# A change to a kernel

A Trainium2 kernel in Tile. Each change is traced through the code before it is run; then its result is given, and at the end why.

## The inputs

From the reference program:

~~~python
D_MODEL = 1024
BATCH = 1
SEQ = 256
DEPTH = 2
N_BRANCH = 4
BRANCH_W = D_MODEL // 4
POOL_WINDOWS = (2, 4, 8, 16)
POOL_GW = BRANCH_W // len(POOL_WINDOWS)
CONV_W = 3
DA_HEADS = 4
DA_HEAD_DIM = BRANCH_W // (2 * DA_HEADS)
DA_V_DIM = 2 * DA_HEAD_DIM
ROPE_THETA = 10000.0
Q_BLOCK = 128
SG_CHUNK = 128
SG_GROUPS = 4
SG_GW = BRANCH_W // SG_GROUPS
N_GROUPS = 4
EXPERTS_PER_GROUP = 4
N_EXPERTS = N_GROUPS * EXPERTS_PER_GROUP
TOP_K = 2
EXPERT_HIDDEN = 256
IN_COLS = BRANCH_W + 3 * BRANCH_W + 3 * BRANCH_W + 2 * BRANCH_W + N_BRANCH * D_MODEL
LN_EPS = 1e-5
NEG_INF = -1e30
DEEPNORM_ALPHA = (2 * DEPTH) ** 0.25
DEEPNORM_BETA = (8 * DEPTH) ** -0.25
kernel_name = 'hybrid_gated_pool_conv_diffattn_sgmlp_hmoe'
_drawn_inputs = setup_inputs
def setup_inputs(seed: int = 0) -> dict:
    key = jax.random.key(seed)
    ks = jax.random.split(key, 32)
    f32 = jnp.float32
    L = DEPTH
    def nrm(k, shape, scale):
        return jax.random.normal(k, shape, f32) * scale
    return {
        'x': nrm(ks[0], (BATCH, SEQ, D_MODEL), 1.0),
        'w_in': nrm(ks[1], (L, D_MODEL, IN_COLS), D_MODEL ** -0.5),
        'pool_w': nrm(ks[2], (L, len(POOL_WINDOWS), POOL_GW, POOL_GW), POOL_GW ** -0.5),
        'pool_scale': 1.0 + nrm(ks[3], (L, BRANCH_W), 0.02),
        'conv_w': nrm(ks[4], (L, CONV_W, BRANCH_W), CONV_W ** -0.5),
        'lam_q1': nrm(ks[5], (L, DA_HEAD_DIM), 0.1),
        'lam_k1': nrm(ks[6], (L, DA_HEAD_DIM), 0.1),
        'lam_q2': nrm(ks[7], (L, DA_HEAD_DIM), 0.1),
        'lam_k2': nrm(ks[8], (L, DA_HEAD_DIM), 0.1),
        'subln_g': 1.0 + nrm(ks[9], (L, DA_V_DIM), 0.02),
        'sg_ln_g': 1.0 + nrm(ks[10], (L, BRANCH_W), 0.02),
        'sg_ln_b': nrm(ks[11], (L, BRANCH_W), 0.02),
        'sg_w': nrm(ks[12], (L, SG_GROUPS, SG_CHUNK, SG_CHUNK), SG_CHUNK ** -0.5),
        'sg_b': 1.0 + nrm(ks[13], (L, SG_GROUPS, SG_CHUNK), 0.02),
        'w_branch': nrm(ks[14], (L, N_BRANCH, BRANCH_W, D_MODEL), BRANCH_W ** -0.5),
        'w_o': nrm(ks[15], (L, D_MODEL, D_MODEL), D_MODEL ** -0.5 * DEEPNORM_BETA),
        'ln1_g': 1.0 + nrm(ks[16], (L, D_MODEL), 0.02),
        'ln1_b': nrm(ks[17], (L, D_MODEL), 0.02),
        'w_rg': nrm(ks[18], (L, D_MODEL, N_GROUPS), D_MODEL ** -0.5),
        'b_rg': nrm(ks[19], (L, N_GROUPS), 0.01),
        'w_re': nrm(ks[20], (L, N_GROUPS, D_MODEL, EXPERTS_PER_GROUP), D_MODEL ** -0.5),
        'b_re': nrm(ks[21], (L, N_GROUPS, EXPERTS_PER_GROUP), 0.01),
        'w_gate': nrm(ks[22], (L, N_EXPERTS, D_MODEL, EXPERT_HIDDEN), D_MODEL ** -0.5),
        'w_up': nrm(ks[23], (L, N_EXPERTS, D_MODEL, EXPERT_HIDDEN), D_MODEL ** -0.5),
        'w_down': nrm(ks[24], (L, N_EXPERTS, EXPERT_HIDDEN, D_MODEL), EXPERT_HIDDEN ** -0.5 * DEEPNORM_BETA),
        'ln2_g': 1.0 + nrm(ks[25], (L, D_MODEL), 0.02),
        'ln2_b': nrm(ks[26], (L, D_MODEL), 0.02),
    }
def setup_inputs(seed=0):
    import zlib
    import numpy as np
    out = dict(_drawn_inputs(seed))
    spreads = {}
    factors = {'pool_scale': 8.0,
     'lam_q1': 3.562,
     'lam_k1': 3.184,
     'lam_q2': 3.397,
     'lam_k2': 6.155,
     'subln_g': 7.321,
     'sg_ln_g': 31.405,
     'sg_ln_b': 29.984,
     'sg_b': 21.436,
     'b_rg': 6.313,
     'b_re': 25.624}
    for name, (base, spread) in spreads.items():
        noise = np.random.default_rng([zlib.crc32(name.encode()), seed]).standard_normal(out[name].shape)
        drawn = base * np.exp(spread * noise) if base else spread * noise
        out[name] = __import__('jax').numpy.asarray(drawn.astype(out[name].dtype))
    for name, factor in factors.items():
        out[name] = (out[name] * factor).astype(out[name].dtype)
    return out
~~~

## The kernel

This version passes the check below. Parts that the changes do not touch are left out, as marked.

~~~python
import math
from contextlib import ExitStack, nullcontext
import numpy as np
import concourse.bass as bass
import concourse.tile as tile
from concourse import mybir
from concourse._compat import with_exitstack
F32 = mybir.dt.float32
F32R = mybir.dt.float32r
BF16 = mybir.dt.bfloat16
I32 = mybir.dt.int32
AF = mybir.ActivationFunctionType
OP = mybir.AluOpType
AX = mybir.AxisListType
L = 2
S = 256
D = 1024
P = 128
KD = D // P
ALPHA = (2 * L) ** 0.25
EPS = 1e-5
NU = 81
SCALE = 32 ** -0.5
RAW = 4
SPL = 8
CAP = 64
NE = 16
NP = NE // 2
CYCLE = RAW + SPL
FIRST = CYCLE + 3
WARM = 10
FIRST_E = 33
C_COS, C_SIN, C_RC, C_IOTA, C_PERM, C_ID, C_REV, C_15 = 0, 256, 512, 544, 800, 928, 1056, 1060
C_N = 1076
W_PS, W_CW, W_SB, W_R, W_WS, W_PW, W_G1, W_B1 = 0, 2, 8, 12, 172, 684, 940, 948
W_N = 956
B_SUB, B_SG, B_SBB, B_R, B_LAM = 0, 256, 512, 768, 788
B_N = 916
def unit_names():
    n = [("p", c) for c in ("u", "vv", "v", "q", "k", "pool", "gb", "gc", "h")]
    for half in range(2):
        for bi, br in enumerate((0, 1, 3, 2)):
            n += [("t", br, half, 0), ("t", br, half, 1)]
            if bi % 2 == 0:
                n.append(("b", br, {0: 1, 3: 2}[br], half))
    n += [("o", kh, half) for kh in range(2) for half in range(2)]
    n += [("g", e, kh) if kh < 2 else ("d", e) for e in range(NE) for kh in range(3)]
    return n
@with_exitstack
def trunk(ctx: ExitStack, tc: tile.TileContext, x, xT, wu, rows, brow, lnp, cst, ut, out):
    nc = tc.nc
    V, A, G, T = nc.vector, nc.scalar, nc.gpsimd, nc.tensor
    dp = ctx.enter_context(tc.tile_pool(name="dp", bufs=1, space=bass.MemoryType.DRAM))
    x2d = dp.tile([P, 2, D], F32, name="x2d")
    cp = ctx.enter_context(tc.tile_pool(name="cp", bufs=1))
    raw_p = ctx.enter_context(tc.tile_pool(name="raw", bufs=RAW))
    sp_p = ctx.enter_context(tc.tile_pool(name="sp", bufs=SPL))
    mp = ctx.enter_context(tc.tile_pool(name="mp", bufs=1))
    big = ctx.enter_context(tc.tile_pool(name="big", bufs=1))
    sm = ctx.enter_context(tc.tile_pool(name="sm", bufs=2))
    ps_mm = ctx.enter_context(tc.tile_pool(name="ps_mm", bufs=4, space=bass.MemoryType.PSUM))
    ps_dn = ctx.enter_context(tc.tile_pool(name="ps_dn", bufs=2, space=bass.MemoryType.PSUM))
    ps_sm = ctx.enter_context(tc.tile_pool(name="ps_sm", bufs=2, space=bass.MemoryType.PSUM))
    uid = [0]
    def nm(s):
        uid[0] += 1
        return f"{s}{uid[0]}"
    def f32(ap):
        return ap.bitcast(F32)
    def split(src, hi, lo, eng=V):
        A.copy(hi, src)
        eng.tensor_tensor(lo, src, f32(hi), op=OP.subtract)
    def psum():
        return ps_mm.tile([P, 512], F32, tag="mm", name=nm("mm"))
    def psumd():
        return ps_dn.tile([P, 512], F32, tag="dn", name=nm("dn"))
    def psum2():
        return [psumd(), psumd()]
    def psums():
        return ps_sm.tile([P, 512], F32, tag="sm", name=nm("ps"))
    class Unit:
        def __init__(self, l, i, pieces=1, raw=None):
            self.raw = raw if raw is not None else raw_p.tile([P, 2048], F32, tag="raw", name=nm("raw"))
            for q in range(pieces):
                c = slice(q * 2048 // pieces, (q + 1) * 2048 // pieces)
                self.load = nc.sync.dma_start(self.raw[:, c], wu[l * NU + i][:, c])
            self.parts = {}
            self.pool = (0, 1) if l > 0 and i < 3 else (1,) if 3 <= i < 9 else ()
        def quarter(self, q):
            if q % 2 == 0:
                hl = sp_p.tile([P, 2, 1024], F32R, tag="sp", name=nm("sp"))
                self.parts[q // 2] = (hl[:, 0], hl[:, 1])
            c = slice(q % 2 * 512, q % 2 * 512 + 512)
            split(self.raw[:, q * 512:(q + 1) * 512], *(h[:, c] for h in self.parts[q // 2]))
        def half(self, q, eng=None):
            if q not in self.parts:
                eng = eng or (G if q in self.pool else V)
                hl = sp_p.tile([P, 2, 1024], F32R, tag="sp", name=nm("sp"))
                hi, lo = hl[:, 0], hl[:, 1]
                split(self.raw[:, q * 1024:(q + 1) * 1024], hi, lo, eng)
                self.parts[q] = (hi, lo)
            return self.parts[q]
        def views(self, q, k):
            w = 1024 // k
            hi, lo = self.half(q)
            return [(hi[:, i * w:(i + 1) * w], lo[:, i * w:(i + 1) * w]) for i in range(k)]
    def begin():
        xr = raw_p.tile([P, 2048], F32, tag="raw", name=nm("xr"))
        thi = big.tile([P, KD, S], F32R, tag="thi", name=nm("thi"))
        tlo = big.tile([P, KD, S], F32R, tag="tlo", name=nm("tlo"))
        u = Unit(0, 0, 0)
        for q in range(4):
            c = slice(q * 512, (q + 1) * 512)
            k = slice(q * 2, q * 2 + 2)
            nc.sync.dma_start(xr[:, c], xT[:, c])
            nc.sync.dma_start(u.raw[:, c], wu[0][:, c])
# ... lines 117 to 119 left out
    warm = mp.tile([P, 512], BF16, tag="T16b", name="warm")
    G.memset(warm, 0.0)
    pw_ = psumd()
    for _ in range(WARM):
        T.matmul(pw_, warm[:, :P], warm, start=True, stop=True)
    u_, *first = begin()
    early = [u_, Unit(0, 1, 2), Unit(0, 2), Unit(0, 3)]
    cs = cp.tile([P, C_N], F32, name="cs")
    utb = cp.tile([P, 2, P], BF16, name="utb")
# ... lines 129 to 131 left out
    oneb = cp.tile([P, P], BF16, name="oneb")
    G.memset(oneb, 1.0)
    onef = cp.tile([P, P], F32, name="onef")
# ... lines 135 to 142 left out
    identb = cp.tile([P, P], BF16, name="identb")
    G.tensor_copy(identb, ident)
    maskb = utb[:, 1, :]
    idr = cp.tile([P, P], F32R, name="idr")
    G.tensor_copy(idr, ident)
    def rstd_of(var, n, tag):
        v = sm.tile([P, n], F32, tag=tag + "v", name=nm("v"))
        V.tensor_scalar(v, var, EPS, None, op0=OP.add)
        y = sm.tile([P, n], F32, tag=tag + "y", name=nm("y"))
        V.tensor_scalar(y.bitcast(I32), v.bitcast(I32), -0.5, 1597463007.0, op0=OP.mult, op1=OP.add)
        hv = sm.tile([P, n], F32, tag=tag + "hv", name=nm("hv"))
        V.tensor_scalar(hv, v, -0.5, None, op0=OP.mult)
        for _ in range(3):
            a = sm.tile([P, n], F32, tag=tag + "a", name=nm("a"))
            if n == 1:
                V.scalar_tensor_tensor(a, y, hv[:, 0:1], y, op0=OP.mult, op1=OP.mult)
            else:
                V.tensor_tensor(a, y, y, op=OP.mult)
                V.tensor_tensor(a, a, hv, op=OP.mult)
            y2 = sm.tile([P, n], F32, tag=tag + "y2", name=nm("y2"))
            V.scalar_tensor_tensor(y2, a, 1.5, y, op0=OP.add, op1=OP.mult)
            y = y2
        return y
    def three(ps, pairs, first=True, last=True):
        n = len(pairs) * 3
        i = 0
        for ah, al, bh, bl in pairs:
            for a, b in ((ah, bh), (al, bh), (ah, bl)):
                T.matmul(ps, a, b, start=(first and i == 0), stop=(last and i == n - 1))
                i += 1
    def stats(src, tag, w):
        st = sm.tile([P, len(src), 6], F32, tag=tag + "st", name=nm("st"))
        for i, s_ in enumerate(src):
            V.bn_stats(st[:, i, :], s_)
        mv = sm.tile([P, 2], F32, tag=tag + "mv", name=nm("mv"))
        V.bn_aggr(mv, st)
        return mv, rstd_of(mv[:, 1:2], 1, tag)
    def manual():
        return tc.manual_schedule(engines={mybir.EngineType.PE, mybir.EngineType.Activation, mybir.EngineType.DVE})
    HS = [slice(0, 512), slice(512, 1024)]
    def load_norm(l, i):
        r = []
        for j in range(2):
            r.append(mp.tile([P, D], F32, tag="gate", bufs=2, name=nm("lnp")))
            nc.sync.dma_start(r[j], lnp[l, i + j].partition_broadcast(P))
        return r
    def residual(x1, t, half, ps):
        V.scalar_tensor_tensor(x1[:, t, HS[half]], x1[:, t, HS[half]], ALPHA, ps, op0=OP.mult, op1=OP.add)
    def tr4(src, t, half):
        tp = psums()
        for k in range(4):
            T.transpose(tp[:, k * P:(k + 1) * P], src[:, t, (half * 4 + k) * P:(half * 4 + k + 1) * P], ident)
        return tp.rearrange("p (k c) -> p k c", k=4)
    def row_to_channels(src, dst, t, half):
        A.copy(dst[:, half * 4:half * 4 + 4, t * P:(t + 1) * P], tr4(src, t, half))
    def row_to_parts(src, hi, lo, t, half):
        d = (slice(None), slice(half * 4, half * 4 + 4), slice(t * P, (t + 1) * P))
        split(tr4(src, t, half), hi[d], lo[d])
    class Norm:
        def __init__(self, st, mv=None):
            t_ = lambda s_, w=1: sm.tile([P, w], F32, tag="ln" + s_, name=nm("n" + s_))
            self.mv = mv
            if mv is None:
                self.mv = t_("mv", 2)
                V.bn_aggr(self.mv, st)
            self.v, self.y, self.hv, self.nmu, self.a = t_("v"), t_("y"), t_("hv"), t_("nmu"), t_("a")
            V.tensor_scalar(self.v, self.mv[:, 1:2], EPS, None, op0=OP.add)
            V.tensor_scalar(self.y.bitcast(I32), self.v.bitcast(I32), -0.5, 1597463007.0, op0=OP.mult, op1=OP.add)
            V.tensor_scalar(self.hv, self.v, -0.5, None, op0=OP.mult)
            if mv is None:
                V.tensor_scalar(self.nmu, self.mv[:, 0:1], -1.0, None, op0=OP.mult)
        def newton(self):
            V.scalar_tensor_tensor(self.a, self.y, self.hv[:, 0:1], self.y, op0=OP.mult, op1=OP.mult)
            V.scalar_tensor_tensor(self.y, self.a, 1.5, self.y, op0=OP.add, op1=OP.mult)
        def all(self):
            for _ in range(3):
                self.newton()
        def offset(self):
            self.nmr = sm.tile([P, 1], F32, tag="lnnmr", name=nm("nmr"))
            V.tensor_tensor(self.nmr, self.nmu, self.y, op=OP.mult)
        def scale(self, xs, g, src):
            return V.scalar_tensor_tensor(xs, src, self.mv[:, 0:1], g, op0=OP.subtract, op1=OP.mult)
        def shift(self, xs, b):
            return V.scalar_tensor_tensor(xs, xs, self.y[:, 0:1], b, op0=OP.mult, op1=OP.add)
    class Router:
        def __init__(self, nrm, sw, lg, t):
            self.nrm, self.sw, self.lg, self.t = nrm, sw, lg, t
        def new(self, s_, shape, dt=F32):
            return sm.tile([P] + shape, dt, tag="r" + s_, name=nm("r" + s_))
        def first(self, s_, src, w):
            m = self.new("m" + s_, [w])
            V.tensor_reduce(m, src, axis=AX.X, op=OP.max)
            yield
            c = self.new("c" + s_, [w, 4])
            V.tensor_tensor(c, src, m[:, :, None].to_broadcast([P, w, 4]), op=OP.is_equal)
            yield
            V.tensor_tensor(c, c, rev[:, None, :].to_broadcast([P, w, 4]), op=OP.mult)
# ... lines 240 to 267 left out
        def both(self):
            self.sel = self.new("sel", [16], BF16)
            V.tensor_tensor(self.sel, *(s_.rearrange("p g e -> p (g e)") for s_ in self.sels), op=OP.add)
        def slot(self, rk):
            self.s16 = self.new("s16", [16])
            V.scalar_tensor_tensor(self.s16, rk, 1.0, self.sel, op0=OP.add, op1=OP.mult)
# ... lines 274 to 304 left out
    def step(gen, n=1):
        for _ in range(n):
            next(gen, None)
    def finish(*gens):
        left = list(gens)
        while left:
            left = [g for g in left if next(g, left) is not left]
    def slots_tile():
        return mp.tile([P, S], F32R, tag="QT", bufs=2, name=nm("QT"))
    def act_tile():
        return mp.tile([P, 256], F32, tag="yc", bufs=2, name=nm("si"))
    def parts_tile():
        return mp.tile([P, 2, 512], F32R, tag="gate", bufs=2, name=nm("yy"))
    def expert_act(ps, gate, si=None):
        si = si or act_tile()
        A.activation(si, ps[:, 0:256], AF.Silu)
        V.scalar_tensor_tensor(si, ps[:, 256:512], gate, si, op0=OP.mult, op1=OP.mult)
        return si
    def parts_of(ps, yy=None):
        yy = parts_tile() if yy is None else yy
        split(ps, yy[:, 0], yy[:, 1])
        return yy
    def tail(l, x_in, mhi, mlo, rw, wg, sw, unit, last):
        tks = [slice(0, P), slice(P, 2 * P)]
        x1 = big.tile([P, 2, D], F32, tag="xtok", name=nm("x1"))
        nc.sync.dma_start(x1, x_in)
        gb1 = load_norm(l, 0)
        rT = big.tile([P, KD, S], F32, tag="acc", name=nm("rT"))
        xh = big.tile([P, 2, D], F32R, tag="thi", name=nm("xh"))
        xl = big.tile([P, 2, D], F32R, tag="tlo", name=nm("xl"))
        po = [[psum(), psum()] for _ in range(2)]
        wo = {}
        for kh in range(2):
            for half in range(2):
                u = unit()
                wo[kh, half] = u.views(0, 2) + u.views(1, 2)
        feed = [(e, j) for p in range(NP + 1) for e, j in
                ([(2 * p + i, j) for j in range(2) for i in range(2)] if p < NP else [])
                + ([(2 * p - 2 + i, 2) for i in range(2)] if p else [])]
        at = {f_: i for i, f_ in enumerate(feed)}
        us = []
        limit = len(feed) + (0 if last else 4)
        def look(n):
            while len(us) < min(n, limit):
                i = len(us)
                if i >= len(feed):
                    us.append(Unit(l + 1, i - len(feed)))
                else:
                    if i == 8:
                        two.append(mp.tile([P, 4096], F32, tag="T16a", name=nm("w2")))
                    if i in (8, 9):
                        r = two[0][:, (i - 8) * 2048:(i - 7) * 2048]
                    elif i == 10:
                        r = big.tile([P, 2048], F32, tag="acc", name=nm("w1"))
                    else:
                        r = None if (i if i < 8 else i - FIRST) % CYCLE in range(RAW) else sp_p.tile([P, 2048], F32, tag="sp", name=nm("wr"))
                    us.append(Unit(l, FIRST_E + 3 * feed[i][0] + feed[i][1], raw=r))
        two = []
        def raw(e, j):
            i = at[e, j]
            look(min(i + FIRST, FIRST + 8) if i < 11 else i + CYCLE)
            return us[i].raw
        def out_part(t, kh, half):
            three(po[t][half], [(mhi[:, 4 * kh + k, tks[t]], mlo[:, 4 * kh + k, tks[t]], *wo[kh, half][k]) for k in range(4)],
                  first=(kh == 0), last=(kh == 1))
        def res(t, half, st):
            residual(x1, t, half, po[t][half])
            V.bn_stats(st[:, half, :], x1[:, t, HS[half]])
        def parts(t, half, n_):
            xs = x1[:, t, HS[half]]
            A.activation(xs, xs, AF.Identity, bias=n_.nmr, scale=n_.y)
            split(xs, xh[:, t, HS[half]], xl[:, t, HS[half]], G)
        def logits(lg, t, ks):
            for k in ks:
                T.matmul(lg, rT[:, k, tks[t]], wg[:, k, 0:20], start=(k == 0), stop=(k == KD - 1))
        Q = [mp.tile([P, NE, CAP], F32R, tag="qk", bufs=2, name=nm("Q")) for _ in range(2)]
        rts = [None, None]
        def rank(t):
            rk = psums()[:, :16]
            if t == 1:
                T.matmul(rk, oneb, rts[0].sel, start=True, stop=False)
            for i in range(2):
                T.matmul(rk, utb[:, 0, :], rts[t].sels[i].rearrange("p g e -> p (g e)"), start=(t == 0 and i == 0), stop=(i == 1))
            rts[t].both()
            rts[t].slot(rk)
        def slots(t, e0, n):
            V.tensor_tensor(Q[t][:, e0:e0 + n, :], iota[:, None, :CAP].to_broadcast([P, n, CAP]),
                            rts[t].s16[:, e0:e0 + n, None].to_broadcast([P, n, CAP]), op=OP.is_equal)
        xg = [None, None]
        pgs = {}
        def gather(c, k, t):
            if xg[c] is None:
                xg[c] = mp.tile([P, KD, 512], F32, tag="T16b" if c == 0 else "T16a", name=nm("xg"))
            if t == 0:
                pgs[k] = psumd() if c or k == 4 else psums() if k == 5 else psum()
            for i, xx in enumerate((xh, xl)):
                T.matmul(pgs[k], xx[:, t, k * P:(k + 1) * P], Q[t][:, 8 * c:8 * c + 8, :].rearrange("p e s -> p (e s)"),
                         start=(t == 0 and i == 0), stop=(t == 1 and i == 1))
        def gathered(c, k):
            g_, b_ = rw[:, W_G1 + k:W_G1 + k + 1], rw[:, W_B1 + k:W_B1 + k + 1]
            if k % 2 == 0:
                A.activation(xg[c][:, k, :], pgs[k], AF.Identity, bias=b_, scale=g_)
            else:
                V.tensor_scalar(xg[c][:, k, :], pgs[k], g_, b_, op0=OP.mult, op1=OP.add)
        look(8)
        def keep_warm(q, n):
            ps = psumd()
            for _ in range(n):
                T.matmul(ps, idr, q[:, 0:8, :].rearrange("p e s -> p (e s)"), start=True, stop=True)
        with manual():
            st = [sm.tile([P, 2, 6], F32, tag=f"lnst{t}", name=nm("st")) for t in range(2)]
            out_part(0, 0, 0)
            out_part(0, 0, 1)
            out_part(0, 1, 0)
            res(0, 0, st[0])
            out_part(0, 1, 1)
            row_to_channels(x1, rT, 0, 0)
            res(0, 1, st[0])
            n0 = Norm(st[0])
            out_part(1, 0, 0)
            row_to_channels(x1, rT, 0, 1)
            lg0 = psumd()[:, :20]
            n0.all()
            n0.offset()
            parts(0, 0, n0)
            parts(0, 1, n0)
            logits(lg0, 0, range(KD))
            r0 = rts[0] = Router(n0, sw, lg0, 0)
            c0 = r0.choose()
            step(c0, 2)
            out_part(1, 1, 0)
            finish(c0)
            out_part(1, 0, 1)
            res(1, 0, st[1])
            rank(0)
            slots(0, 0, NE)
            row_to_channels(x1, rT, 1, 0)
            out_part(1, 1, 1)
            lg1 = psumd()[:, :20]
            logits(lg1, 1, range(4))
            res(1, 1, st[1])
            gather(0, 0, 0)
            row_to_channels(x1, rT, 1, 1)
            gather(0, 1, 0)
            gather(0, 2, 0)
            logits(lg1, 1, range(4, 8))
            n1 = Norm(st[1])
            n1.all()
            r1 = rts[1] = Router(n1, sw, lg1, 1)
            c1 = r1.choose()
            step(c1, 2)
            n1.offset()
            parts(1, 0, n1)
            parts(1, 1, n1)
            for k in (3, 4, 5):
                gather(0, k, 0)
            keep_warm(Q[0], 4)
            finish(c1)
            rank(1)
            slots(1, 0, 8)
            keep_warm(Q[0], 4)
            for k in range(4):
                gather(0, k, 1)
                gathered(0, k)
            for k in range(4, 8):
                if k > 5:
                    gather(0, k, 0)
                gather(0, k, 1)
                gathered(0, k)
            slots(1, 8, 8)
            finish(r0.gate(), r1.gate())
            gs = sm.tile([P, NP], F32, tag="gs", name=nm("gs"))
            key = sm.tile([P, 16], F32, tag="key", name=nm("key"))
            top = sm.tile([P, 8], F32, tag="top", name=nm("top"))
            topi = sm.tile([P, 8], I32, tag="topi", name=nm("topi"))
            ei = sm.tile([P, 8], I32, tag="ei", name=nm("ei"))
            def slot_gates():
                gp = psumd()[:, :NE * 2].rearrange("p (a b) -> p a b", b=4)
                for p_ in range(NP):
                    for t in range(2):
                        T.matmul(gp[:, p_, :], Q[t][:, 2 * p_:2 * p_ + 2, :].rearrange("p e s -> p (e s)"),
                                 rts[t].gh[:, 2 * p_:2 * p_ + 2, :].rearrange("p a b -> p (a b)"), start=(t == 0), stop=(t == 1))
                for j in range(2):
                    r = slice(j * CAP, (j + 1) * CAP)
                    V.tensor_reduce(gs[r, :], gp[r, :, 2 * j:2 * j + 2], axis=AX.X, op=OP.add)
            def counts():
                cn = psumd()[:, :16]
                for t in range(2):
                    T.matmul(cn, oneb, rts[t].sel, start=(t == 0), stop=(t == 1))
                V.scalar_tensor_tensor(key, cn, 16.0, down15, op0=OP.mult, op1=OP.add)
                V.max(top, key)
                V.tensor_copy(topi, top)
                V.tensor_scalar(ei, topi, 15, None, op0=OP.bitwise_and)
                V.tensor_scalar(ei, ei, -3, 45 + l * NU + FIRST_E, op0=OP.mult, op1=OP.add)
            def spare(i, base, q, gt):
                oh = sm.tile([P, 16], F32, tag="oh", name=nm("oh"))
                V.tensor_scalar(oh, key, top[:, i:i + 1], None, op0=OP.is_equal)
                for t in range(2):
                    sg = sm.tile([P, 2], F32, tag="osg", name=nm("osg"))
                    for j, v in enumerate((rts[t].s16, rts[t].g16)):
                        m = sm.tile([P, 16], F32, tag="om", name=nm("om"))
                        V.tensor_tensor(m, v, oh, op=OP.mult)
                        V.tensor_reduce(sg[:, 0:1] if j == 0 else gt[:, t:t + 1], m, axis=AX.X, op=OP.add)
                    V.tensor_scalar(q[t].rearrange("p (j s) -> p j s", j=2),
                                    iota[:, None, base:base + CAP].to_broadcast([P, 2, CAP]), sg[:, 0:1], None, op0=OP.is_equal)
            def fetch(i, ww, wd):
                eu = nc.values_load(ei[0:1, i:i + 1], engines=(mybir.EngineType.SP,), min_val=l * NU + FIRST_E,
                                    max_val=l * NU + FIRST_E + 45)
                for j, w in enumerate((ww[:, 0:2048], ww[:, 2048:4096], wd)):
                    nc.sync.dma_start(w, wu[bass.ds(eu + j, 1)].rearrange("a p c -> p (a c)"))
            def gu(p, kh, ps):
                w = [raw(2 * p + j, kh) for j in range(2)]
                for k in range(4):
                    for j in range(2):
                        c = (p % 4) * P + j * CAP
                        T.matmul(ps[j * CAP:(j + 1) * CAP, :], xg[p // 4][:, 4 * kh + k, c:c + CAP],
                                 w[j][:, k * 512:(k + 1) * 512], start=(kh == 0 and k == 0), stop=(kh == 1 and k == 3))
            def down(p, aT, pd, halves=(0, 1)):
                w = [raw(2 * p + j, 2) for j in range(2)]
                for half in halves:
                    for k in range(2):
                        for j in range(2):
                            c = slice(j * CAP, (j + 1) * CAP)
                            T.matmul(pd[half][c, :], aT[:, k, c], w[j][:, k * 1024 + half * 512:k * 1024 + (half + 1) * 512],
                                     start=(k == 0), stop=(k == 1))
            def scatter(p, qt, yy, halves=(0, 1), ts=(0, 1)):
                for half in halves:
                    for t in ts:
                        for i in range(2):
                            T.matmul(acc[t][half], qt[:, tks[t]], yy[half][:, i], start=(p == 0 and i == 0), stop=(p == NP - 1 and i == 1))
            def residual_parts(t):
                hl = big.tile([P, 2, D], F32R, tag="acc", name=nm("hl"))
                A.mul(hl[:, 0], x1[:, t, :], ALPHA)
                V.scalar_tensor_tensor(hl[:, 1], x1[:, t, :], ALPHA, f32(hl[:, 0]), op0=OP.mult, op1=OP.subtract)
                return hl
            def residual_mm(t, hl):
                for half in range(2):
                    for i in range(2):
                        T.matmul(acc[t][half], idr, hl[:, i, HS[half]], start=False, stop=False)
            def start(p):
                ps = psums()
                gu(p, 0, ps)
                return ps
            def turn(p, si, todo=None, qt=None):
                tp = psums()
                for t in range(2):
                    T.transpose(tp[:, tks[t]], f32(Q[t][:, 2 * p:2 * p + 2, :].rearrange("p e s -> p (e s)")), ident)
                if todo:
                    scatter(*todo)
                for j in range(2):
                    T.transpose(tp[:, S + j * P:S + (j + 1) * P], si[:, j * P:(j + 1) * P], ident)
                aT = mp.tile([P, 2, P], F32, tag="aT", bufs=2, name=nm("aT"))
                A.copy(aT, tp[:, S:].rearrange("p (j q) -> p j q", j=2))
                qt = qt or slots_tile()
                A.copy(qt, tp[:, :S])
                return qt, aT
            def end(p, ps, si=None):
                gu(p, 1, ps)
                return expert_act(ps, gs[:, p:p + 1], si)
            def out_(p, qt, aT):
                pd = [psumd(), psumd()]
                down(p, aT, pd)
                return p, qt, [parts_of(pd[half]) for half in range(2)]
# ... lines 568 to 572 left out
            for t in range(2):
                for half in range(2):
                    xs = x1[:, t, HS[half]]
                    V.tensor_tensor(xs, xs, gb1[0][:, HS[half]], op=OP.mult)
                    V.tensor_tensor(xs, xs, gb1[1][:, HS[half]], op=OP.add)
            acc = None
            todo = None
            more = {1: (0, 1, 2, 3), 2: (4, 5, 6, 7)}
            def pair(p, si, todo, ps=None):
                ps = ps or start(p + 1)
                qt, aT = turn(p, si)
                if todo:
                    scatter(*todo)
                si = end(p + 1, ps)
                for k in more.get(p, ()):
                    for t in range(2):
                        gather(1, k, t)
                    gathered(1, k)
                return si, out_(p, qt, aT)
            si, todo = pair(0, si, None)
            acc = [[psum(), psum()] for _ in range(2)]
            for p in range(1, 4):
                si, todo = pair(p, si, todo)
                if p == 1:
                    most = nc.values_load(topi[0:1, 0:1], min_val=0, max_val=16 * S + 15)
            oo = big.tile([P, 1040], F32, tag="tlo", name=nm("oo"))
# ... lines 599 to 601 left out
            ww = mp.tile([P, 4096], F32, tag="T16b", name=nm("ow"))
            wd = big.tile([P, 2048], F32, tag="thi", name=nm("od"))
        with tc.If(most > 16 * CAP + 15):
            fetch(0, ww, wd)
        with manual():
# ... lines 607 to 612 left out
            gb2 = big.tile([P, 2, D], F32, tag="acc", name=nm("lnp"))
# ... lines 614 to 618 left out
        def turn6():
            return turn(6, si, qt=qt)[1]
        def end6():
            end(7, ps, si7)
        def out6(aT, half):
            pd = {half: psumd()}
            down(6, aT, pd, (half,))
            parts_of(pd[half], yy[half])
        overflow(topi, most, spare, fetch, ww, wd, oo, fq, fg, x1, acc, (turn6, end6, out6))
        todo, si = (6, qt, yy), si7
        with manual():
            if last:
                A.activation(gs[:, 0:1], gs[:, 0:1], AF.Square)
            qt, aT = turn(7, si, (*todo, (0, 1), (0,)))
            pd = [psumd(), psumd()]
            down(7, aT, pd)
            yl_ = big.tile([P, 2, 2, 512], F32R, tag="xtok", name=nm("yl"))
# ... lines 636 to 639 left out
            for t in range(2):
                scatter(7, qt, yy, (0, 1), (t,))
            y = mp.tile([P, 2, D], F32, tag="T16a", name=nm("y"))
            if not last:
                nhi = big.tile([P, KD, S], F32R, tag="thi", name=nm("nhi"))
                nlo = big.tile([P, KD, S], F32R, tag="tlo", name=nm("nlo"))
            def split_next(n):
                for i in n if not last else ():
                    for q in range(2):
                        us[len(feed) + i].half(q, G)
            split_next((0, 1))
            if not last:
                keep_warm(Q[0], 18)
            st = [sm.tile([P, 2, 6], F32, tag=f"lnst{t}", name=nm("st")) for t in range(2)]
            def done(t, half):
                if last:
                    nc.sync.dma_start(out[t * P:(t + 1) * P, HS[half]], y[:, t, HS[half]])
                else:
                    row_to_parts(y, nhi, nlo, t, half)
            def scale(n_, t, half):
                n_.scale(y[:, t, HS[half]], gb2[:, 0, HS[half]], acc[t][half])
            def shift(n_, t, half):
                n_.shift(y[:, t, HS[half]], gb2[:, 1, HS[half]])
            def norm2(t):
                n_ = Norm(st[t])
                n_.newton()
                for half in range(2):
                    scale(n_, t, half)
                    n_.newton()
                for half in range(2):
                    shift(n_, t, half)
            for half in range(2):
                V.bn_stats(st[0][:, half, :], acc[0][half])
            if last:
                sq = sm.tile([P, 6], F32, tag="sq", name=nm("sq"))
                mv = sq[:, 4:6]
                for half in range(2):
                    A.activation(y[:, 1, HS[half]], acc[1][half], AF.Identity, accum_out=sq[:, half:half + 1])
                n0 = Norm(st[0])
                nmu = sm.tile([P, 1], F32, tag="nmu2", name=nm("nmu"))
                V.tensor_scalar(nmu, sq[:, 0:1], sq[:, 1:2], -1.0 / D, op0=OP.add, op1=OP.mult)
                n0.newton()
                for half in range(2):
                    A.activation(y[:, 1, HS[half]], acc[1][half], AF.Square, bias=nmu, accum_out=sq[:, 2 + half:3 + half])
                scale(n0, 0, 0)
                for half in range(2):
                    ys = y[:, 1, HS[half]]
                    A.activation(ys, acc[1][half], AF.Identity, bias=nmu)
                    G.tensor_tensor(ys, ys, gb2[:, 0, HS[half]], op=OP.mult)
                n0.newton()
                scale(n0, 0, 1)
                n0.newton()
                ys = y[:, 0, HS[0]]
                A.mul(ys, ys, n0.y)
                V.tensor_scalar(mv[:, 1:2], sq[:, 2:3], sq[:, 3:4], 1.0 / D, op0=OP.add, op1=OP.mult)
# ... lines 695 to 697 left out
                done(0, 1)
                G.tensor_tensor(ys, ys, gb2[:, 1, HS[0]], op=OP.add)
                n1.newton()
                n1.newton()
# ... lines 702 to 705 left out
                done(1, 1)
            else:
                norm2(0)
                for half in range(2):
                    V.bn_stats(st[1][:, half, :], acc[1][half])
                    done(0, half)
                split_next((2, 3))
# ... lines 713 to 715 left out
                nc.sync.dma_start(x2d, y)
        return None if last else (x2d, nhi, nlo, us[len(feed):])
    def overflow(topi, k0, spare, fetch, ww, wd, oo, q, gt, x1, acc, pair):
        tks = [slice(0, P), slice(P, 2 * P)]
        xs = oo[:, 0:512].rearrange("p (k s) -> p k s", k=KD)
        si = oo[:, 512:640]
        aT = oo[:, 640:768]
        yo = sp_p.tile([P, 2, 512], F32R, tag="sp", name=nm("yo"))
        qt = slots_tile()
        def chunk(i, base, pair=None):
            if i or base > CAP:
                fetch(i, ww, wd)
                spare(i, base, q, gt)
            pg = psumd()
            for k in range(KD):
                for t in range(2):
                    T.matmul(pg[:, k * CAP:(k + 1) * CAP], x1[:, t, k * P:(k + 1) * P], q[t][:, :CAP], start=(t == 0), stop=(t == 1))
            A.copy(xs, pg.rearrange("p (k s) -> p k s", k=KD))
            if pair:
                at = pair[0]()
            gp = psumd()[:, :1]
            for t in range(2):
                T.matmul(gp, q[t], gt[:, t:t + 1], start=(t == 0), stop=(t == 1))
            g_ = sm.tile([P, 1], F32, tag="og", name=nm("og"))
            V.tensor_copy(g_, gp)
            tp = psumd()[:, :S]
            for t in range(2):
                T.transpose(tp[:, tks[t]], q[t], ident)
            V.tensor_copy(qt, tp)
            ps = psumd()
            wv = ww.rearrange("p (k g j c) -> p k j g c", k=KD, g=2, j=2)
            for k in range(KD):
# ... lines 748 to 752 left out
            if pair:
                pair[2](at, 0)
            tp = psumd()[:, :P]
            T.transpose(tp, si, ident)
            A.copy(aT, tp)
            if pair:
                pair[2](at, 1)
            pd = psumd()
            for k in range(2):
                for j in range(2):
# ... lines 763 to 767 left out
            for t in range(2):
                for half in range(2):
                    r = slice(half * CAP, (half + 1) * CAP)
                    for i_ in range(2):
                        T.matmul(acc[t][half], qt[r, tks[t]], yy[r, i_], start=False, stop=False)
        def past(base, i):
            k_ = nc.values_load(topi[0:1, i:i + 1], min_val=0, max_val=16 * S + 15) if i or base > CAP else k0
            first = i == 0 and base == CAP
            with tc.If(k_ > 16 * base + 15) as c:
                with manual():
                    chunk(i, base, pair if first else None)
                if i == 0 and base + CAP < S:
                    past(base + CAP, 0)
# ... lines 781 to 789 left out
    def layer(l, x_in, thi, tlo, last, early):
        nxt_u = [0]
        def unit():
            i = nxt_u[0]
            nxt_u[0] += 1
            if i < len(early):
                return early[i]
            return Unit(l, i)
        lam_init = 0.8 - 0.6 * math.exp(-0.3 * l)
        tks = [slice(0, P), slice(P, 2 * P)]
        merged = big.tile([P, 2, D], F32, tag="acc", name=nm("acc"))
        mhi = mlo = None
        if True:
            us = [unit() for _ in range(2)]
            rw = big.tile([P, W_N], F32, tag="rw", name=nm("rw"))
            bc = big.tile([P, B_N], F32, tag="bc", name=nm("bc"))
            with tc.issue_after(early[3].load.ins) if l == 0 else nullcontext():
                nc.sync.dma_start(rw, rows[l])
                nc.sync.dma_start(bc, brow[l].partition_broadcast(P))
            misc = big.tile([P, 2048], F32, tag="xtok", name=nm("misc"))
# ... lines 810 to 812 left out
            ps = {}
            for i, q, t in [(i, q, t) for i in range(2) for q in range(4) for t in range(2)] if l == 0 else \
                    [(i, q, t) for t in range(2) for i in range(2) for q in range(4)]:
                if q == 0:
                    ps[i, t] = psum()[:, :256]
                w = us[i].views(q // 2, 4)[q % 2 * 2:q % 2 * 2 + 2]
                three(ps[i, t], [(thi[:, 2 * q + k, tks[t]], tlo[:, 2 * q + k, tks[t]], *w[k]) for k in range(2)],
                      first=(q == 0), last=(q == 3))
                if q == 3:
                    A.activation(uv[:, t, i * 256:(i + 1) * 256], ps[i, t], AF.Gelu_apprx_tanh)
            u = unit()
            pv = [psum()[:, :256] for _ in range(2)]
            for q in range(2):
                for t in range(2):
                    three(pv[t], [(thi[:, 4 * q + k, tks[t]], tlo[:, 4 * q + k, tks[t]], *w) for k, w in enumerate(u.views(q, 4))],
                          first=(q == 0), last=(q == 1))
            for t in range(2):
                A.copy(vt[:, t, :], pv[t])
            wr = rw[:, W_R:W_R + 160].rearrange("p (k c) -> p k c", k=KD)
            wg = big.tile([P, KD, 40], F32, tag="wg", name=nm("wg"))
            V.tensor_tensor(wg[:, :, 0:20], wr, rw[:, W_G1:W_G1 + 8, None].to_broadcast([P, KD, 20]), op=OP.mult)
            V.tensor_tensor(wg[:, :, 20:40], wr, rw[:, W_B1:W_B1 + 8, None].to_broadcast([P, KD, 20]), op=OP.mult)
            wsum = sm.tile([P, 40], F32, tag="wsum", name=nm("wsum"))
            V.tensor_reduce(wsum, wg.rearrange("p k c -> p c k"), axis=AX.X, op=OP.add)
            pw = psums()[:, :40]
            T.matmul(pw, onef, wsum, start=True, stop=True)
            sw = sm.tile([P, 40], F32, tag="sw", name=nm("sw"))
            V.tensor_copy(sw[:, 0:20], pw[:, 0:20])
            V.tensor_tensor(sw[:, 20:40], pw[:, 20:40], bc[:, B_R:B_R + 20], op=OP.add)
            def proj_ch():
                u = unit()
                res = [psum()[:, :S] for _ in range(2)]
                for q in range(2):
                    for j in range(2):
                        c = slice(j * P, (j + 1) * P)
                        three(res[j], [(w[0][:, c], w[1][:, c], thi[:, 4 * q + k, :], tlo[:, 4 * q + k, :])
                                       for k, w in enumerate(u.views(q, 4))], first=(q == 0), last=(q == 1))
                return res
            yhl = mp.tile([P, 2, 4, 2, S], F32R, tag="T16b", name=nm("yhl"))
            yh = [yhl[:, 0, b_] for b_ in range(4)]
            yl = [yhl[:, 1, b_] for b_ in range(4)]
            scr = mp.tile([P, 2 * 1024 + 4 * 272 * 2], F32, tag="T16a", name=nm("scr"))
            sc_n = [0]
            ct_n = [0]
            def ct():
                i = ct_n[0] % 4
                ct_n[0] += 1
                return scr[:, 2048 + i * 544:2048 + (i + 1) * 544].rearrange("p (j t) -> p j t", j=2)
            rot = []
            for name in ("q", "k"):
                res = proj_ch()
                src = mp.tile([P, 2, S], F32, tag="qk", bufs=2, name=nm("qk"))
# ... lines 865 to 873 left out
            def get_lam(after):
                pr = sm.tile([P, 2, 32], F32, tag="lam", name=nm("pr"))
# ... lines 876 to 878 left out
                ls = sm.tile([P, 2], F32, tag="ls", name=nm("ls"))
                V.tensor_reduce(ls, pr, axis=AX.X, op=OP.add)
                le = sm.tile([P, 2], F32, tag="le", name=nm("le"))
                with tc.issue_after(after.ins):
                    A.activation(le, ls, AF.Exp)
                lam = sm.tile([P, 1], F32, tag="lm", name=nm("lm"))
# ... lines 885 to 888 left out
            for t in range(2):
                nk = (t + 1) * P
                po = psums()[:, :256]
                for hp in range(2):
# ... lines 893 to 900 left out
                    mx = sm.tile([P, 2, 2], F32, tag="mx", name=nm("mx"))
# ... lines 902 to 907 left out
                    den = sm.tile([P, 2, 2], F32, tag="den", name=nm("den"))
# ... lines 909 to 924 left out
                    aT = mp.tile([P, 2, 256], F32, tag="aT", bufs=2, name=nm("aT"))[:, :, :nk]
# ... lines 926 to 931 left out
                sq = mp.tile([P, 256], F32, tag="yc", bufs=2, name=nm("sq"))
                A.activation(sq, po, AF.Square, scale=0.125)
                ssum = sm.tile([P, 4], F32, tag="ssum", name=nm("ssum"))
                V.tensor_reduce(ssum, sq.rearrange("p (h e) -> p h e", h=4), axis=AX.X, op=OP.add)
                rs = rstd_of(ssum, 4, "rms")
                yc = mp.tile([P, 256], F32, tag="yc", bufs=2, name=nm("yc"))
# ... lines 938 to 944 left out
            PADW = 16
# ... lines 946 to 996 left out
            for t in range(2):
                vv = uv[:, t, 256:]
                mv, rs = stats([vv], "sgl", 256)
                vn = mp.tile([P, 256], F32, tag="yc", bufs=2, name=nm("vn"))
# ... lines 1001 to 1003 left out
                yd = mp.tile([P, 256], F32, tag="yc", bufs=2, name=nm("yd"))
# ... lines 1005 to 1015 left out
            for half in range(2):
                wb = None
                for bi, br in enumerate((0, 1, 3, 2)):
                    g_ = mp.tile([P, 2, 512], F32, tag="gate", bufs=2, name=nm("gate"))
# ... lines 1020 to 1039 left out
                if half == 0:
                    mhl = mp.tile([P, 2, KD, S], F32R, tag="T16a", name=nm("mhl"))
# ... lines 1042 to 1054 left out
def constants():
    c = np.zeros((P, C_N), np.float32)
    half = 16
# ... lines 1058 to 1061 left out
    c[:, C_COS:C_COS + 256] = np.tile(co, (8, 1))
    c[:, C_SIN:C_SIN + 256] = np.tile(np.concatenate([-si, si], 0), (4, 1))
# ... lines 1064 to 1083 left out
COLS = {"pool": 0, "gb": 256, "gc": 512, "h": 768, "q": 1024, "k": 1280, "v": 1536, "u": 1792, "vv": 2048}
def kernel(**inputs):
    import concourse.bacc as bacc
    from concourse.bass_utils import run_bass_kernel_spmd
    I = {k: np.asarray(v) for k, v in inputs.items()}
    f = np.float32
    def kt(w):
        k = w.shape[0] // P
        return w.reshape(k, P, w.shape[1]).transpose(1, 0, 2).reshape(P, 2048)
# ... lines 1093 to 1116 left out
    for l in range(L):
# ... lines 1118 to 1128 left out
        brow[l, B_SUB:B_SUB + 256] = np.tile(I["subln_g"][l], 4)
# ... lines 1130 to 1146 left out
    for name, a in arrs.items():
        a = np.ascontiguousarray(a)
        arrays[f"in_{name}_dram"] = a
        args.append(nc.dram_tensor(f"in_{name}_dram", a.shape, mybir.dt.from_np(a.dtype), kind="ExternalInput").ap())
    args.append(nc.dram_tensor("out_0_dram", (S, D), F32, kind="ExternalOutput").ap())
# ... lines 1152 to 1156 left out
~~~

## The check

Each version is built for the chip and then run in the instruction-level simulator with its race detector on. The run must end, and the outputs must be finite and agree with the reference within bounds. A version can fail by a data race, a semaphore race, a deadlock, NaN or inf, wrong values, a read of memory that it has not written, or a refusal by the build. The simulator fills memory that was never written with NaN and refuses most reads of bytes that still belong to an earlier tile. Tile gives a tile its slot at its first write; tiles of one tag take their slots in the order in which the code first writes them, while other ready work may be reordered; a deadlock over slots is found when the kernel is built. The race detector takes semaphore waits and drains, with what follows from them, as order. Queue order serves between TensorE's matmuls and transposes, except in the row-tile case below; on another engine it does not order a compute instruction's write after an earlier compute instruction's read, whatever the distance. It also counts as data races, when nothing orders them, two engines on one PSUM bank and 32-partition quadrant, reads included; two matmuls from different row tiles of one tiling mode into one bank and quadrant; and two Pool instructions in which different Q7 cores both read or both write the same 16 partitions, the cores being counted from each operand's start partition. A wait on an engine's compute instruction covers its earlier compute instructions. Most reads of SBUF or PSUM bytes last written under another tensor's name are refused, padding included.

## Change 1, to the kernel above

~~~diff
--- before.py
+++ after.py
@@ -186,15 +186,13 @@
             r.append(mp.tile([P, D], F32, tag="gate", bufs=2, name=nm("lnp")))
             nc.sync.dma_start(r[j], lnp[l, i + j].partition_broadcast(P))
         return r
-    def residual(x1, t, half, ps):
-        V.scalar_tensor_tensor(x1[:, t, HS[half]], x1[:, t, HS[half]], ALPHA, ps, op0=OP.mult, op1=OP.add)
-    def tr4(src, t, half):
+    def tr4(src, t, half, ks=range(4)):
         tp = psums()
-        for k in range(4):
+        for k in ks:
             T.transpose(tp[:, k * P:(k + 1) * P], src[:, t, (half * 4 + k) * P:(half * 4 + k + 1) * P], ident)
-        return tp.rearrange("p (k c) -> p k c", k=4)
-    def row_to_channels(src, dst, t, half):
-        A.copy(dst[:, half * 4:half * 4 + 4, t * P:(t + 1) * P], tr4(src, t, half))
+        return tp.rearrange("p (k c) -> p k c", k=4)[:, ks[0]:ks[-1] + 1, :]
+    def row_to_channels(src, dst, t, half, ks=range(4)):
+        A.copy(dst[:, half * 4 + ks[0]:half * 4 + ks[-1] + 1, t * P:(t + 1) * P], tr4(src, t, half, ks))
     def row_to_parts(src, hi, lo, t, half):
         d = (slice(None), slice(half * 4, half * 4 + 4), slice(t * P, (t + 1) * P))
         split(tr4(src, t, half), hi[d], lo[d])
@@ -367,9 +365,15 @@
         def out_part(t, kh, half):
             three(po[t][half], [(mhi[:, 4 * kh + k, tks[t]], mlo[:, 4 * kh + k, tks[t]], *wo[kh, half][k]) for k in range(4)],
                   first=(kh == 0), last=(kh == 1))
-        def res(t, half, st):
-            residual(x1, t, half, po[t][half])
-            V.bn_stats(st[:, half, :], x1[:, t, HS[half]])
+        def out_quarter(t, half, q):
+            c = slice(q * 256, (q + 1) * 256)
+            three(po[t][half][:, c], [(mhi[:, 4 * kh + k, tks[t]], mlo[:, 4 * kh + k, tks[t]], wo[kh, half][k][0][:, c], wo[kh, half][k][1][:, c])
+                                      for kh in range(2) for k in range(4)])
+        def res(t, half, st, qs=(0, 1)):
+            c = slice(half * 512 + qs[0] * 256, half * 512 + qs[-1] * 256 + 256)
+            V.scalar_tensor_tensor(x1[:, t, c], x1[:, t, c], ALPHA, po[t][half][:, qs[0] * 256:qs[-1] * 256 + 256], op0=OP.mult, op1=OP.add)
+            for q in qs:
+                V.bn_stats(st[:, 2 * half + q, :], x1[:, t, half * 512 + q * 256:half * 512 + (q + 1) * 256])
         def parts(t, half, n_):
             xs = x1[:, t, HS[half]]
             A.activation(xs, xs, AF.Identity, bias=n_.nmr, scale=n_.y)
@@ -396,7 +400,7 @@
             if xg[c] is None:
                 xg[c] = mp.tile([P, KD, 512], F32, tag="T16b" if c == 0 else "T16a", name=nm("xg"))
             if t == 0:
-                pgs[k] = psumd() if c or k == 4 else psums() if k == 5 else psum()
+                pgs[k] = psumd() if c or k in (4, 6) else psums() if k == 5 else psum()
             for i, xx in enumerate((xh, xl)):
                 T.matmul(pgs[k], xx[:, t, k * P:(k + 1) * P], Q[t][:, 8 * c:8 * c + 8, :].rearrange("p e s -> p (e s)"),
                          start=(t == 0 and i == 0), stop=(t == 1 and i == 1))
@@ -412,7 +416,7 @@
             for _ in range(n):
                 T.matmul(ps, idr, q[:, 0:8, :].rearrange("p e s -> p (e s)"), start=True, stop=True)
         with manual():
-            st = [sm.tile([P, 2, 6], F32, tag=f"lnst{t}", name=nm("st")) for t in range(2)]
+            st = [sm.tile([P, 4, 6], F32, tag=f"lnst{t}", name=nm("st")) for t in range(2)]
             out_part(0, 0, 0)
             out_part(0, 0, 1)
             out_part(0, 1, 0)
@@ -434,20 +438,22 @@
             step(c0, 2)
             out_part(1, 1, 0)
             finish(c0)
-            out_part(1, 0, 1)
+            out_quarter(1, 1, 0)
             res(1, 0, st[1])
             rank(0)
+            row_to_channels(x1, rT, 1, 0)
             slots(0, 0, NE)
-            row_to_channels(x1, rT, 1, 0)
-            out_part(1, 1, 1)
+            out_quarter(1, 1, 1)
+            res(1, 1, st[1], (0,))
             lg1 = psumd()[:, :20]
             logits(lg1, 1, range(4))
-            res(1, 1, st[1])
+            row_to_channels(x1, rT, 1, 1, range(0, 2))
             gather(0, 0, 0)
-            row_to_channels(x1, rT, 1, 1)
+            res(1, 1, st[1], (1,))
+            row_to_channels(x1, rT, 1, 1, range(2, 4))
             gather(0, 1, 0)
+            logits(lg1, 1, range(4, 8))
             gather(0, 2, 0)
-            logits(lg1, 1, range(4, 8))
             n1 = Norm(st[1])
             n1.all()
             r1 = rts[1] = Router(n1, sw, lg1, 1)
@@ -456,9 +462,9 @@
             n1.offset()
             parts(1, 0, n1)
             parts(1, 1, n1)
-            for k in (3, 4, 5):
+            for k in (3, 4, 5, 6):
                 gather(0, k, 0)
-            keep_warm(Q[0], 4)
+            keep_warm(Q[0], 2)
             finish(c1)
             rank(1)
             slots(1, 0, 8)
@@ -467,7 +473,7 @@
                 gather(0, k, 1)
                 gathered(0, k)
             for k in range(4, 8):
-                if k > 5:
+                if k > 6:
                     gather(0, k, 0)
                 gather(0, k, 1)
                 gathered(0, k)
~~~

### Trace

1. The diff, hunk by hunk.
 - Helpers: `residual` is removed. `tr4` and `row_to_channels` take `ks`, and touch `sm`-tag PSUM tiles and `rT`.
 - `out_quarter` is new and writes 256 columns of `po[t][half]`. `res` takes `qs` and writes `x1` and `st[:, 2*half+q, :]`.
 - `gather`: `pgs[6]` for `c == 0` moves from `psum()` (tag `mm`, 4 slots) to `psumd()` (tag `dn`, 2 slots).
 - `st` grows from `[P, 2, 6]` to `[P, 4, 6]`, tags `lnst0` and `lnst1`.
 - Manual order for t = 1: the halves become quarters, the transposes are split, and logits and gathers are reordered.
 - The early gathers become `(3, 4, 5, 6)` and the first `keep_warm` goes from 4 matmuls to 2.
 - The late loop gathers t = 0 only for `k > 6`.

2. Helpers. With `range(4)` the slice is `0:4`, as before. With `range(0, 2)`, the transposes fill tp columns 0..255, the returned view is `0:2`, and rT rows 4..5 are written. With `range(2, 4)`, a fresh tile has columns 256..511 filled, the view is `2:4`, and rT rows 6..7 are written. Is an unwritten column read? No: the slice `[:, ks[0]:ks[-1] + 1, :]` covers exactly the columns transposed. Is the removed `residual` still called? Its only printed caller was `res`, whose new body does the operation itself.

3. `out_quarter(1, 1, 0)` runs `three` on 8 pairs, which is 24 matmuls with start on the first and stop on the last, into columns 0..255 of `po[1][1]`. Then `out_quarter(1, 1, 1)` does the same for columns 256..511.
 - Does the second start damage the first quarter? The PSUM page of the Trainium skill says the first-matmul flag clears written bits over the whole bank but leaves the data. The first quarter's group is already finished and receives no further accumulation, so its sums stay.
 - The operands are `wo[kh, half][k][0][:, c]` and `[1][:, c]`. Each view is 512 wide, since `views(0, 2)` gives w = 512, so c reaches 512 exactly.
 - `wo[0, 1]` and `wo[1, 1]` both hold 4 entries, so k = 0..3 is in range.
 - Does DVE read the bank while PE writes it? `res(1, 1, st[1], (0,))` stands after both quarters in the program, and the same-tile bank dependency makes it wait for the second quarter.

4. `res` indices.
 - `res(0, 0)`: c = 0..511, stats rows 0 and 1.
 - `res(0, 1)`: c = 512..1023, rows 2 and 3.
 - `res(1, 0)`: rows 0 and 1.
 - `(1, 1, (0,))`: c = 512..767, PSUM columns 0..255, row 2.
 - `(1, 1, (1,))`: c = 768..1023, PSUM columns 256..511, row 3.
 Are all four rows of each `st` written before `Norm(st)`? `n0 = Norm(st[0])` follows `res(0, 1)`, and `n1 = Norm(st[1])` follows the `(1,)` call. Four equal groups of 256 combine to the mean and variance over 1024. The later `st` of `[P, 2, 6]` shares the tag with slots sized to the larger tile, and its own two rows are written before use. The growth is 32 bytes per slot.

5. The reordered t = 1 transposes.
 - `row_to_channels(x1, rT, 1, 1, range(0, 2))` reads x1 columns 512..767, written by the `(0,)` res just above it.
 - The `range(2, 4)` call reads 768..1023 after the `(1,)` res.
 - `logits(lg1, 1, range(4, 8))` follows both copies, and `parts(1, ...)`, which overwrites x1, stands later. The data reads hold.

6. The `sm` PSUM tag, 2 slots. The order is `rk` of `rank(0)`, tr(1,0), tr(1,1) first, tr(1,1) second, `pgs[5]`, `rk` of `rank(1)`. Each `rk` and transpose is consumed by its own call, so only `pgs[5]` stays open and `rank(1)` uses the other slot. This closes.

7. The `mm` tag, 4 slots. The `po` tiles are first written in the order 00, 01, 10, 11. `pgs[0]` needs po00, released by `res(0, 0)`, and `pgs[1]` needs po01, released by `res(0, 1)`. `pgs[2]` needs po10, released by `res(1, 0)`, and `pgs[3]` needs po11, released by the `(1,)` res. That last res is in DVE program order before anything that depends on `pgs[3]`. `pgs[7]` comes after `gathered(0, 0..3)`. This closes too.

8. The `dn` tag, 2 slots: `ps_dn = ... bufs=2`. The first writes in this block are, in order:
 - `lg0`, slot A. Its release needs only router 0's reads. The body of `choose` is left out, but `finish(c0)` comes long before.
 - `lg1`, slot B.
 - `pgs[4]`, written by `gather(0, 4, 0)`, takes slot A.
 - `pgs[6]`, written by `gather(0, 6, 0)`, takes slot B once router 1 has read `lg1`.
 - `keep_warm(Q[0], 2)` calls `ps = psumd()` and writes it with `T.matmul(ps, idr, ...)`. It needs a third slot, or one that has been released.

9. Can slot A or slot B be free at that point? `pgs[4]` is still to be written by `gather(0, 4, 1)`, with `stop=(t == 1 and i == 1)`. It is then read by `A.activation(xg[c][:, k, :], pgs[k], ...)` in `gathered(0, 4)`. `pgs[6]` is still to be written by `gather(0, 6, 1)` and read by `gathered(0, 6)`. Both calls stand in `for k in range(4, 8)`, after both `keep_warm` calls. A slot is released only after all accessors of its tile, so neither is free.

10. Could the scheduler bring `gather(0, 4, 1)` ahead of the warm-up matmuls? The block is under `with manual():`, whose engines are PE, Activation and DVE, so the PE order is the written order. The gathers also need `Q[1]`, which `slots(1, 0, 8)` makes after `rank(1)`, itself PE work behind the first `keep_warm`. The cycle is:
 - the warm-up matmul waits for slot A or B;
 - slot A waits for `gathered(0, 4)`, and slot B for `gathered(0, 6)`;
 - each of these waits for its t = 1 gather;
 - that gather is behind the warm-up matmul on PE.

11. Was this cycle absent before? With the old line `k == 4`, `dn` held `lg0`, `lg1`, `pgs[4]`, then the warm-up tile, which took `lg1`'s slot. The second warm-up tile took the same slot after the first was done. Only `pgs[4]` was open, so one slot kept turning. Cutting the count from 4 to 2 still leaves a tile being written. The second call, `keep_warm(Q[0], 4)`, lies between the hunks unchanged and would need a slot in the same way.

12. The late loop: k = 4, 5, 6 skip their t = 0 gather, and k = 7 gathers both. Each k gets t = 0 exactly once, so the values would be right if the program were reached.

13. Weighing. The quarters, statistics, transposes, and the `mm` and `sm` slots all close. The `dn` tag has two slots, both held by `pgs[4]` and `pgs[6]`, when the fixed PE order demands a third tile. This rests on printed lines and holds on every schedule. The forecast is that the build finds a slot deadlock at the first `keep_warm` after the early gathers, before any simulation.

Verdict before the run: it deadlocks (chance of passing: 3 in 100).

### Result

The version deadlocked.

~~~text
DeadlockException: Deadlock detected!
Tile rw715_4401 (needed by I-4403, InstDMACopy from kernel.py::813) is waiting for a slot of tag 'rw' of pool 'big' (bufs=1); all of that tag's slots are held by rw12_148.
Tile raw382_2273 (needed by I-2274, InstDMACopy from kernel.py::86) is waiting for a slot of tag 'raw' of pool 'raw' (bufs=4); all of that tag's slots are held by raw278_1832, raw279_1834, raw280_1836, raw281_1838.
Tile wr390_2336 (needed by I-2337, InstDMACopy from kernel.py::86) is waiting for a slot of tag 'sp' of pool 'sp' (bufs=8); all of that tag's slots are held by wr282_1840, wr283_1842, wr284_1844, wr285_1846, wr378_2265, wr379_2267, wr380_2269, wr381_2271.
Tile dn333_2139 (needed by I-2140, InstMatmult from kernel.py::417) is waiting for a slot of tag 'dn' of pool 'ps_dn' (bufs=2); all of that tag's slots are held by dn330_2130, dn332_2136.
If the tiles on a line above must be live at the same time, raise bufs= for their tag or give some of them another tag.
  line 1158, in kernel: with tile.TileContext(nc, schedule_with_timeline_sim=True) as tc:
~~~

## Trying a fix

Steps 8 to 10 found it: waiting `dn333` is the first warm-up tile, while `dn330` and `dn332` are `pgs[4]` and `pgs[6]`. The `rw`, `raw` and `sp` waits follow from the stall. Both early warm-up calls need the turning `sm` slot, which keeps the early gather.

~~~diff
--- before.py
+++ after.py
@@ -412,6 +412,6 @@
                 V.tensor_scalar(xg[c][:, k, :], pgs[k], g_, b_, op0=OP.mult, op1=OP.add)
         look(8)
-        def keep_warm(q, n):
-            ps = psumd()
+        def keep_warm(q, n, new=psumd):
+            ps = new()
             for _ in range(n):
                 T.matmul(ps, idr, q[:, 0:8, :].rearrange("p e s -> p (e s)"), start=True, stop=True)
@@ -465,9 +465,9 @@
             for k in (3, 4, 5, 6):
                 gather(0, k, 0)
-            keep_warm(Q[0], 2)
+            keep_warm(Q[0], 2, psums)
             finish(c1)
             rank(1)
             slots(1, 0, 8)
-            keep_warm(Q[0], 4)
+            keep_warm(Q[0], 4, psums)
             for k in range(4):
                 gather(0, k, 1)
~~~

With `pgs[5]` holding one of two `sm` slots, the other turns through the last transpose, first warm-up, `rk`, and second warm-up. The second waits for the Vector read in `slot(rk)`, which depends on no later matmul. The count stays at two and no space is added. The late call keeps `dn`. A fault hidden behind the build failure, in the quarters or statistics, remains the smaller risk. Chance of passing: 88 in 100.

The patched version passed the check.

The run confirms that the build orders the patched version and that it passes the check; it was not run on a chip. The patch cures the fault and keeps the early `gather(0, 6, 0)`. Its cost is one more wait: the second warm-up starts only after `slot(rk)` has read `rk`. Putting `pgs[6]` back on `psum()` with its gather left in the late loop would take back the early gather, and was not run.

## Why change 1 failed

The deciding rule is that a slot is given back only after all accessors of its tile. The deadlock follows from it together with `bufs=2` in the code and the written PE order under `manual()`. Before the change `pgs[4]` was the one gather group open in `dn`, so the other slot kept turning for the warm-up tiles.

On a chip. The build stops while the instructions are being ordered, so no program exists and nothing reaches a chip.

The trace in hindsight. The forecast was right. Steps 8 to 10 decided it and hold. Step 8 leaned on the left-out `choose` for the release of `lg0` and `lg1`; the message settles that doubt, since the two holders come after both tiles in the order of first writes. Step 11's remark that `keep_warm(Q[0], 4)` would need a `dn` slot in the same way follows from the code. The closures for quarters, statistics, and the `mm` and `sm` slots fit the patched version, which keeps those lines and passes with the warm-up tiles added to `sm`.

To carry over. When a tile is moved to another tag or first written earlier, count the open tiles of that tag at each later first write that comes before the tile's last use, first writes inside helpers such as `keep_warm` included. If they exceed `bufs=` and the use that would free a slot is ordered behind the waiting write, the build deadlocks.
